# A change to a kernel

A Trainium2 kernel in raw Bass. Each change is traced through the code before it is run; then its result is given, and at the end why.

## The inputs

From the reference program:

~~~python
D_MODEL = 1024
BATCH = 1
SEQ = 256
DEPTH = 2
GRID_W = 64
CTX_LEN = 256
N_MOD = 9
NA_HEADS = 8
HEAD_DIM = 64
NA_WIDTH = NA_HEADS * HEAD_DIM
NA_KH = 8
NA_KW = 16
POOL_GROUPS = 4
POOL_CH = 128
POOL_WIDTH = POOL_GROUPS * POOL_CH
POOL_WINDOWS = (2, 4, 8, 16)
MIX_WIDTH = NA_WIDTH + POOL_WIDTH
IN_WIDTH = 3 * NA_WIDTH + POOL_WIDTH
D_FF = 2816
ROPE_THETA = 10000.0
ROPE_PAIRS = HEAD_DIM // 4
RMS_EPS = 1e-6
NEG_INF = -1e30
DEPTH_2 = 4
CHUNK = 64
N_MIXERS = 3
N_GLA = (DEPTH_2 + 2) // 3
N_MLA = (DEPTH_2 + 1) // 3
N_CONV = DEPTH_2 // 3
ALPHA = (2 * DEPTH_2) ** 0.25
BETA = (8 * DEPTH_2) ** -0.25
LN_EPS = 1e-5
PLE_DIM = 256
D_FF_2 = 4 * D_MODEL
MAX_OFFSET = 4096
GLA_HEADS = 4
GLA_DK = D_MODEL // 2 // GLA_HEADS
GLA_DV = D_MODEL // GLA_HEADS
GLA_GATE_RANK = 16
GLA_TAU = 16.0
GLA_HK = GLA_HEADS * GLA_DK
GLA_HV = GLA_HEADS * GLA_DV
GLA_SPLITS = [GLA_HK, 2 * GLA_HK, 2 * GLA_HK + GLA_HV, 2 * GLA_HK + GLA_HV + D_MODEL]
MLA_HEADS = 8
MLA_NOPE = 128
def setup_inputs(seed=0):
    out = dict(first_inputs(seed))
    for name, value in second_inputs(seed + 1).items():
        if name != "x":
            out[name + "_2"] = value
    return out
def setup_inputs(seed=0):
    import zlib
    import numpy as np
    out = dict(_drawn_inputs(seed))
    spreads = {}
    factors = {'b_mod': 3.867,
     'na_rpb': 8.0,
     'pool_scale': 3.437,
     'gla_b_gate_2': 7.887,
     'gla_norm_g_2': 8.0,
     'mla_q_norm_2': 8.0,
     'mla_kv_norm_2': 8.0}
    for name, (base, spread) in spreads.items():
        noise = np.random.default_rng([zlib.crc32(name.encode()), seed]).standard_normal(out[name].shape)
        drawn = base * np.exp(spread * noise) if base else spread * noise
        out[name] = __import__('jax').numpy.asarray(drawn.astype(out[name].dtype))
    for name, factor in factors.items():
        out[name] = (out[name] * factor).astype(out[name].dtype)
    return out
~~~

## The kernel

This version passes the check below. Parts that the changes do not touch are left out, as marked.

~~~python
from contextlib import ExitStack
import numpy as np
import concourse.bass as bass
from concourse import mybir
F32 = mybir.dt.float32
F32R = mybir.dt.float32r
I32 = mybir.dt.int32
ALU = mybir.AluOpType
ACT = mybir.ActivationFunctionType
AX = mybir.AxisListType
P = 128
D = 1024
DK = D // P
T = 256
TT = 2 * T
DEPTH = 2
DEPTH_2 = 4
N_MOD = 9
D_FF = 2816
FT = D_FF // P
GRID_W = 64
ROWS = T // GRID_W
NA_HEADS, HEAD_DIM, NA_KH, NA_KW = 8, 64, 8, 16
NA_WIDTH = NA_HEADS * HEAD_DIM
POOL_WINDOWS = (2, 4, 8, 16)
ROPE_PAIRS = HEAD_DIM // 4
NEG = -1e30
ALPHA = (2 * DEPTH_2) ** 0.25
CHUNK = 64
GLA_HEADS, GLA_DK, GLA_DV, GLA_RANK, GLA_TAU = 4, 128, 256, 16, 16.0
MLA_HEADS, MLA_NOPE, MLA_ROPE, MLA_V = 8, 128, 64, 128
MLA_SCALE = (MLA_NOPE + MLA_ROPE) ** -0.5
RMS_EPS, LN_EPS = 1e-6, 1e-5
EXPONENT_MAX = 80.0
RAW, CUT = 4, 2
SC = 256
MOD_SLOTS = N_MOD * D // SC
class Signal:
    def __init__(self, sem):
        self.sem, self.n = sem, 0
class Counts:
    def __init__(self, a, d, h=0, l=0, v=0, slot=0):
        self.a, self.d, self.h, self.l, self.v, self.slot = a, d, h, l, v, slot
class Place:
    def __init__(self):
        self.slot, self.side, self.mod_layer, self.mod_slot = 0, 0, 0, 0
        self.a_ready = None
        self.x_ready = None
SIGNALS = (
# ... lines 50 to 69 left out
        self.slot_used = Signal(sems["slot_used"])
        self.act_evicted = Signal(sems["act_evicted"])
        self.dve_evicted = Signal(sems["dve_evicted"])
# ... lines 73 to 82 left out
def constants():
# ... lines 84 to 104 left out
    def counts(length):
        t = np.arange(length)
        out = np.zeros((len(POOL_WINDOWS), length), np.float32)
        for g, w in enumerate(POOL_WINDOWS):
            out[g] = np.clip(t - w // 2 + w, 0, length) - np.clip(t - w // 2, 0, length)
        return np.broadcast_to((1.0 / out).astype(np.float32)[None], (P,) + out.shape).copy()
# ... lines 111 to 123 left out
    c["mla_freq"] = np.stack([np.tile(f, P // half), sign.astype(np.float32)], 1).astype(np.float32)
    c["eye"] = np.eye(P, dtype=np.float32)
    c["mod_sum"] = np.tile(np.eye(2, dtype=np.float32), (2, 1))
    return c
VECTORS = (
# ... lines 129 to 132 left out
COL = {}
for _name, _rows in VECTORS:
    COL[_name] = sum(r for _, r in VECTORS[:[n for n, _ in VECTORS].index(_name)])
N_COLS = sum(r for _, r in VECTORS)
def build(nc, A, out, upto=99):
    with ExitStack() as ctx:
        def sb(name, shape, dt=F32, scope=ctx):
            return scope.enter_context(nc.sbuf_tensor(name, shape, dt))
        sems = {n: ctx.enter_context(nc.semaphore(n)) for n in SIGNALS}
        landed = [ctx.enter_context(nc.semaphore(f"landed{i}")) for i in range(RAW)]
        side_sem = ctx.enter_context(nc.semaphore("side_loaded"))
        C = {n: nc.inline_tensor(v, "table_" + n) for n, v in constants().items()}
        xt = sb("xt", [P, DK, TT])
        a_hi = sb("a_hi", [P, DK, TT], F32R)
# ... lines 147 to 163 left out
        bank = [ctx.enter_context(nc.psum_tensor(f"bank{i}", [P, 512], F32)) for i in range(8)]
        Z = {}
# ... lines 166 to 185 left out
            bias = sb("bias", [P, 2, NA_HEADS, T], F32, h)
# ... lines 187 to 192 left out
        with ExitStack() as h:
# ... lines 194 to 196 left out
            L = sb("decay_sum", [P, GLA_HEADS, T], F32, h)
# ... lines 198 to 233 left out
            cb = sb("cb", [P, DK, T], F32, h)
            cc = sb("cc", [P, DK, T], F32, h)
            cu = sb("cu", [P, DK, T + 2], F32, h)
# ... lines 237 to 240 left out
        rpb_pad = nc.dram_tensor("rpb_pad", [DEPTH, NA_HEADS * (2 * NA_KH - 1), 127], F32)
        total = []
        def walk(who, e):
            S = Signals(sems)
# ... lines 245 to 250 left out
            def val(n, i, step):
                return n if i is None else i * step + n
            def part(flat, col, i, step, n):
                return flat[:, col:col + n] if i is None else flat[:, bass.ds(i * step + col, n)]
            def border():
                if pe or act or dve or pool:
                    for s in (S.act, S.dve, S.pe, S.pool, S.act_evicted, S.dve_evicted, S.hidden_hi, S.hidden_lo, S.mod_rows, S.mod_done):
                        if s.n and not (pe and s is S.pe):
                            e.wait_ge(s.sem, s.n)
                    if at.slot and not pe:
                        e.wait_ge(S.slot_used.sem, 2 * at.slot)
            def rep(times, body, peel=False):
                if times == 1 or peel:
                    body(None, 0)
                    times, start = times - 1, 1
                else:
                    start = 0
                if times == 1:
                    body(None, start)
                elif times and (pe or act or dve or sp):
                    with e.Fori(0, times) as i:
                        body(i, start)
            def load(n, i, step, src, kt=DK, width=SC, view=None):
                if not sp:
                    return
                dst = w_raw[:, n % RAW, 0:kt, 0:width] if view is None else view(w_raw[:, n % RAW, :, :])
                s = src()
                if n >= RAW:
                    count = val(2 * (n - RAW + 1), i, 2 * step)
                    if i is not None:
                        count = e.snap(count)
                    e.wait_ge(S.lo_ready.sem, count)
                e.dma_start(dst, s).then_inc(landed[n % RAW], 16)
# ... lines 284 to 298 left out
            def ahead(n, i, step):
                cut(n + CUT, i, step)
            def three(dst, hi, lo, rhs_hi, rhs_lo, start, stop):
                e.matmul(dst, hi, rhs_hi, start=start, stop=False)
                e.matmul(dst, hi, rhs_lo, start=False, stop=False)
                return e.matmul(dst, lo, rhs_hi, start=False, stop=stop)
# ... lines 305 to 326 left out
            def matrix(w):
                return w.rearrange("(k p) m -> p k m", p=P)
# ... lines 329 to 363 left out
            def mods_done(count):
                S.mod_rows.n += count
                S.mod_turned.n += count
                S.mod_done.n += 2 * count
                at.mod_slot += count
                if at.mod_slot == MOD_SLOTS:
                    at.mod_layer, at.mod_slot = at.mod_layer + 1, 0
            def mods(passes, per):
                def body(i, first):
                    for j in range(per):
                        mod_rows(at.slot + j, i, per, j, per)
                        if j:
                            mod_turn(i, j - 1, per)
                    mod_turn(i, per - 1, per)
                rep(passes, body)
                at.slot += passes * per
                mods_done(passes * per)
            def mod_vec(layer, chunk):
                o = (layer * N_MOD + chunk) * DK * 2
                return mod[:, o:o + 2 * DK].rearrange("p (k s) -> p k s", s=2)
            def gemm(w, kgs, pairs, per, rhs, evict, by, mod_per=0, first_col=0, sums=None, lag=(0, 0), between=None):
                ready, at.a_ready = at.a_ready, None
                each = len(kgs) + mod_per
                step = per * each
                base = by.n
                if dve and mod_per:
                    e.wait_ge(S.dve.sem, S.dve.n)
                last = (S.act_evicted.n, S.dve_evicted.n)
                if pe:
                    e.wait_ge(S.act_evicted.sem, last[0] - lag[0])
                    e.wait_ge(S.dve_evicted.sem, last[1] - lag[1])
                wm = matrix(w) if sp else None
                def body(i, start):
                    for p in range(start * per, (start + 1) * per):
                        n = at.slot + p * each
                        b = bank[2 * (p % 2):2 * (p % 2) + 2]
                        for g, (k0, kt) in enumerate(kgs):
                            if mod_per:
                                mod_rows(n, i, step, p * mod_per + g, per * mod_per)
                                n += 1
                            col = first_col + p * SC
                            load(n, i, step, lambda: wm[:, k0:k0 + kt, col:col + SC] if i is None
                                 else wm[:, k0:k0 + kt, bass.ds(e.snap(i * (per * SC) + col), SC)], kt)
                            if pe:
                                if g == 0 and p == 1 and i is None and lag != (0, 0):
                                    e.wait_ge(S.act_evicted.sem, last[0])
                                    e.wait_ge(S.dve_evicted.sem, last[1])
                                if g == 0 and (p >= 2 or i is not None):
                                    e.wait_ge(by.sem, val(base + 2 * (p - 1), i, 2 * per))
                                slot_products(n, i, step, kt, k0, rhs, b_ap(b), g == 0, g == len(kgs) - 1,
                                              ready if p == 0 and i is None else None)
                            if sums and g == 0 and p:
                                sums(p - 1)
                            ahead(n, i, step)
                            if mod_per:
                                mod_turn(i, p * mod_per + g, per * mod_per)
                            n += 1
                        evict(i, p, per, lambda m: val(2 * n - 1 + m, i, 2 * step), b)
                        if between:
                            next(between, None)
                width = rhs(0)[0].shape[-1]
                def b_ap(b):
                    return [x[:, 0:width] for x in b]
                rep(pairs // per, body, peel=ready is not None)
                if sums:
                    sums(pairs - 1)
                at.slot += pairs * each
                by.n += 2 * pairs
                if mod_per:
                    mods_done(mod_per * pairs)
            def hidden_at(flat, p, m, i, per, n):
                return part(flat, (2 * p + m) * n, i, 2 * per * n, n)
            def cut_hidden(i, p, per, n, base):
                for m in range(2):
                    if act:
                        e.wait_ge(S.dve_evicted.sem, val(base[0] + 2 * p + m + 1, i, 2 * per))
                        e.activation(hidden_at(h_hi_f, p, m, i, per, n), tmp_y[:, m, 0:n], ACT.Copy).then_inc(S.hidden_hi.sem, 1)
                for m in range(2):
                    if dve:
                        e.wait_ge(S.hidden_hi.sem, val(base[1] + 2 * p + m + 1, i, 2 * per))
                        e.tensor_tensor(hidden_at(h_lo_f, p, m, i, per, n), tmp_y[:, m, 0:n],
                                        hidden_at(h_hi_f, p, m, i, per, n).bitcast(F32), ALU.subtract).then_inc(S.hidden_lo.sem, 1)
# ... lines 446 to 500 left out
            def to_z(n, add=False):
                def evict(i, p, per, used, b):
                    for m in range(2):
                        dst = part(z_f, (2 * p + m) * TT, i, 2 * per * TT, n)
                        if act and not add:
                            e.wait_ge(S.slot_used.sem, used(m))
                            e.activation(dst, b[m][:, 0:n], ACT.Copy).then_inc(S.act_evicted.sem, 1)
                        if dve and add:
                            e.wait_ge(S.slot_used.sem, used(m))
                            e.tensor_tensor(dst, dst, b[m][:, 0:n], ALU.add).then_inc(S.dve_evicted.sem, 1)
                return evict
            def residual_to_z(i, p, per, used, b):
                if dve:
                    for m in range(2):
                        e.wait_ge(S.slot_used.sem, used(m))
                        c = (2 * p + m) * TT
                        e.scalar_tensor_tensor(out=part(z_f, c, i, 2 * per * TT, T), in0=part(xt_f, c, i, 2 * per * TT, T),
                                               scalar=ALPHA, in1=b[m][:, 0:T], op0=ALU.mult,
                                               op1=ALU.add).then_inc(S.dve_evicted.sem, 1)
            def copy_to(flat, width, n, scale=1.0, func=ACT.Copy):
                def evict(i, p, per, used, b):
                    if act:
                        for m in range(2):
                            e.wait_ge(S.slot_used.sem, used(m))
                            e.activation(part(flat, (2 * p + m) * width, i, 2 * per * width, n), b[m][:, 0:n],
                                         func, scale=scale).then_inc(S.act_evicted.sem, 1)
                return evict
            def a_op(n):
                return lambda k: (a_hi[:, k, 0:n], a_lo[:, k, 0:n])
            def token_major(w, first_col, slots, n, dst, between=None):
                tb = n // P
                wm = matrix(w) if sp else None
# ... lines 533 to 535 left out
                for s in range(slots):
                    nn = at.slot
                    load(nn, None, 0, lambda: wm[:, :, first_col + s * SC:first_col + (s + 1) * SC])
                    if pe:
# ... lines 540 to 542 left out
                        for t in range(tb):
                            for k in range(DK):
                                x_hi, x_lo = (x[:, k, t * P:t * P + P] for x in (a_hi, a_lo))
                                v_hi, v_lo = (x[:, nn % CUT, k, :] for x in (w_hi, w_lo))
                                mm = three(bank[s % 2 * tb + t][:, 0:SC], x_hi, x_lo, v_hi, v_lo, k == 0, k == DK - 1)
                        mm.then_inc(S.slot_used.sem, 2)
                    ahead(nn, None, 0)
                    if dve:
                        e.wait_ge(S.slot_used.sem, 2 * nn + 2)
                        for t in range(tb):
                            e.tensor_copy(dst(t, s), bank[s % 2 * tb + t][:, 0:SC]).then_inc(S.dve_evicted.sem, 1)
                    S.dve_evicted.n += tb
                    at.slot += 1
                    if between:
                        next(between, None)
            def column_sum(src, k, tiles, n, square, ready=None):
                if square:
                    if act:
                        if k >= 2:
                            e.wait_ge(S.pe.sem, S.pe.n - 1)
                        if ready:
                            e.wait_ge(ready[0].sem, ready[1])
                        e.activation(tmp_g[:, k % 2, 0:n], src(k), ACT.Square).then_inc(S.act.sem, 1)
                    S.act.n += 1
                if pe:
# ... lines 568 to 573 left out
                S.pe.n += 1
            def column_sums(src, tiles, n, square):
                for k in range(tiles):
                    column_sum(src, k, tiles, n, square)
            def z_sums(n, by, square):
                base = by.n
                def sums(p):
                    for m in range(2):
                        column_sum(lambda k: z[:, k, 0:n], 2 * p + m, DK, n, square, (by, base + 2 * p + m + 1))
                return sums
            def inverse_root(n, scale, eps):
                if act:
                    e.wait_ge(S.pe.sem, S.pe.n)
                    e.activation(r_tmp[:, 0:n], bank[6][:, 0:n], ACT.Sqrt, bias=stat[:, eps:eps + 1], scale=scale).then_inc(S.act.sem, 1)
                S.act.n += 1
                if dve:
                    e.wait_ge(S.act.sem, S.act.n)
                    e.reciprocal(r_tmp[:, 0:n], r_tmp[:, 0:n]).then_inc(S.dve.sem, 1)
                S.dve.n += 1
            def vec(name, row, n=1):
                return cols[:, COL[name] + row:COL[name] + row + n]
            def streams(n):
                return [(s, slice(s * T, s * T + T)) for s in range(n // T)]
            def factor(layer, g_row, chunk, add, times):
                if dve:
                    g = vec("norm_g", (layer * 6 + g_row) * DK, DK).unsqueeze(2).to_broadcast([P, DK, 2])
                    e.scalar_tensor_tensor(out=fac[:, :, :], in0=mod_vec(layer, chunk), scalar=add if add else times,
                                           in1=g, op0=ALU.add if add else ALU.mult, op1=ALU.mult).then_inc(S.dve.sem, 1)
                S.dve.n += 1
            def pre_norm(layer, g_row, chunk, n):
# ... lines 604 to 618 left out
                for j in range(len(tiles) + lag):
                    if j < len(tiles):
# ... lines 621 to 625 left out
                        if act:
                            e.wait_ge(S.dve.sem, S.dve.n)
                            e.activation(a_hi[:, k, c], z[:, k, c], ACT.Identity, bias=shift[:, k, s:s + 1]).then_inc(S.act.sem, 1)
                        S.act.n += 1
                        scaled[j] = S.act.n
# ... lines 631 to 640 left out
            def post_norm(layer, g_row, chunk, n, times):
# ... lines 642 to 648 left out
                for j in range(len(tiles) + 1):
# ... lines 650 to 653 left out
                    if dve and j:
                        k, s, c = tiles[j - 1]
                        e.wait_ge(S.dve.sem, base + max(2 * j - 2, 1))
                        e.tensor_tensor(xt[:, k, c], xt[:, k, c], z[:, k, c], ALU.add).then_inc(S.dve.sem, 1)
                S.dve.n += 2 * len(tiles)
                each = n // T
                at.x_ready = [min(base + 2 * ((k + 1) * each - 1) + 3, S.dve.n) for k in range(DK)]
            def hidden_ready(tiles):
                n = S.hidden_lo.n
                if pe:
                    e.wait_ge(S.hidden_lo.sem, n - 2)
                at.a_ready = {tiles - 2: (S.hidden_lo, n - 1), tiles - 1: (S.hidden_lo, n)}
# ... lines 666 to 672 left out
                    if dve:
                        e.wait_ge(S.act_evicted.sem, S.act_evicted.n)
                    kgs = [(k, min(DK, tiles - k)) for k in range(0, tiles, DK)]
                    rhs = (lambda k: (h_hi_f[:, k * n:k * n + n], h_lo_f[:, k * n:k * n + n]))
                    by = S.dve_evicted if j else S.act_evicted
                    gemm(w_d[t0 * P:(t0 + tiles) * P, :], kgs, 4, 4, rhs, to_z(n, add=j > 0), by, mod_per=0 if j else mod_down, lag=(0, 2),
                         sums=z_sums(n, by, True) if j == len(parts) - 1 else None)
                post_norm(layer, 4 * f + 1, 6 * f + 2, n, 0.5)
            def attention(units, v_of, p_buf, pt_buf, finish, vm):
                U = len(units)
                first = {"act": S.act.n, "dve": S.dve.n, "pe": S.pe.n}
                order = {"act": [], "dve": [], "pe": []}
                for t in range(U + 2):
                    if t < U:
                        order["pe"].append(("scores", t))
                        order["act"] += [("copy", t)] * (units[t]["biased"] < units[t]["keys"])
                        order["dve"] += [("bias", t)] * (units[t]["biased"] > 0) + [("max", t)]
                    if 0 <= t - 1 < U:
                        order["act"].append(("exp", t - 1))
                        order["dve"] += [("recip", t - 1), ("norm", t - 1)]
                        order["pe"].append(("turn", t - 1))
                    if 0 <= t - 2 < U:
                        order["dve"].append(("turned", t - 2))
                        if (t - 2) % 2:
                            order["pe"].append(("pv", t - 2))
                            if ((t - 2) // 2) % vm == vm - 1:
                                order["act"].append(("o_hi", t - 2))
                                order["dve"].append(("o_lo", t - 2))
                count = {step: (name, first[name] + j + 1) for name in order for j, step in enumerate(order[name])}
                signal = {"act": S.act, "dve": S.dve, "pe": S.pe}
                def after(kind, u):
                    if (kind, u) in count:
                        name, n = count[(kind, u)]
                        e.wait_ge(signal[name].sem, n)
                for kind, u in order.get(who, []):
                    x = units[u]
                    n, b = x["keys"], x["biased"]
                    pr, head = p_buf[:, u % 3, 0:n], u // 2
                    s_bank, t_bank, o_bank = bank[u % 2], bank[2 + u % 2], bank[4 + head // vm % 2]
                    top, den, inv = (stat[:, o + u % 2:o + u % 2 + 1] for o in (2, 4, 6))
                    if kind == "scores":
                        after("bias", u - 2)
                        after("copy", u - 2)
# ... lines 716 to 723 left out
                    elif kind == "bias":
                        after("scores", u)
                        after("copy", u)
                        after("turn", u - 3)
                        e.tensor_tensor(pr[:, 0:b], s_bank[:, 0:b], x["bias"], ALU.add).then_inc(S.dve.sem, 1)
                    elif kind == "max":
                        after("bias", u)
                        after("copy", u)
                        after("exp", u - 2)
                        e.tensor_reduce(top, pr, AX.X, ALU.max, negate=True).then_inc(S.dve.sem, 1)
                    elif kind == "exp":
                        after("max", u)
                        after("recip", u - 2)
                        e.activation(pr, pr, ACT.Exp, bias=top, accum_out=den).then_inc(S.act.sem, 1)
                    elif kind == "recip":
                        after("exp", u)
# ... lines 740 to 771 left out
                S.pe.n += len(order["pe"])
            def side_load(dst, src):
                if pool:
                    e.dma_start(dst, src).then_inc(side_sem, 16)
                at.side += 16
            def side_wait():
                e.wait_ge(side_sem, at.side)
            def begin():
# ... lines 780 to 817 left out
                if act:
                    e.wait_ge(S.dve.sem, S.dve.n)
                    e.activation(c_act[:, :, 0], vec("c", 0, DK), ACT.Silu).then_inc(S.act.sem, 1)
                    e.activation(c_act[:, :, 1], vec("c_ctx", 0, DK), ACT.Silu).then_inc(S.act.sem, 1)
                    e.wait_ge(S.act.sem, S.act.n + 2)
                S.act.n += 2
# ... lines 824 to 861 left out
            def rope_na():
                base_p, base_d = S.pe.n, S.dve.n
                for j in range(8):
                    b = bank[6 + j % 2][:, 0:T]
                    if pe:
                        if j >= 2:
                            e.wait_ge(S.dve.sem, base_d + 3 * (j - 1))
                        e.matmul(b, Z["na_swap"][:, :], qk[:, j, 0:T], start=True, stop=True).then_inc(S.pe.sem, 1)
                    if dve:
                        e.tensor_tensor(tmp_g[:, j % 2, 0:T], qk[:, j, 0:T], Z["na_cos"][:, :], ALU.mult).then_inc(S.dve.sem, 1)
                        e.wait_ge(S.pe.sem, base_p + j + 1)
                        e.tensor_tensor(tmp_y[:, j % 2, 0:T], b, Z["na_sin"][:, :], ALU.mult).then_inc(S.dve.sem, 1)
                        e.wait_ge(S.dve.sem, base_d + 3 * j + 2)
                        e.tensor_tensor(qk[:, j, 0:T], tmp_g[:, j % 2, 0:T], tmp_y[:, j % 2, 0:T], ALU.add).then_inc(S.dve.sem, 1)
                S.pe.n += 8
# ... lines 877 to 881 left out
                def step(op):
                    if pool:
                        op().then_inc(S.pool.sem, 1)
                        e.wait_ge(S.pool.sem, S.pool.n + 1)
                    S.pool.n += 1
# ... lines 887 to 926 left out
            def mix(layer, last):
# ... lines 928 to 995 left out
                post_norm(layer, 3, 5, n, 1.0)
            def e_border():
                if not pool:
                    border()
            def pe_wait_all():
                if pe:
                    e.wait_ge(S.dve.sem, S.dve.n)
            def cut_x():
                done = {}
                for k in range(DK):
                    if act:
                        if k == 0:
                            e.wait_ge(S.slot_used.sem, 2 * at.slot)
                        e.wait_ge(S.dve.sem, at.x_ready[k])
                        e.activation(a_hi[:, k, 0:T], xt[:, k, 0:T], ACT.Copy).then_inc(S.act.sem, 1)
# ... lines 1011 to 1017 left out
            def layer_norm(i, j, project=None):
# ... lines 1019 to 1035 left out
                for k in range(DK + 2):
                    if k < DK:
# ... lines 1038 to 1041 left out
                        if act:
                            e.wait_ge(S.dve.sem, S.dve.n)
                            e.activation(a_hi[:, k, 0:T], z[:, k, 0:T], ACT.Identity, bias=vec("ln_b_2", row + k)).then_inc(S.act.sem, 1)
                            e.activation(xt[:, k, 0:T], z[:, k, 0:T], ACT.Identity, bias=vec("ln_b_2", row + k)).then_inc(S.act.sem, 1)
                        S.act.n += 2
                        scaled[k] = S.act.n - 1
# ... lines 1048 to 1058 left out
            def mlp(i):
                base = Counts(a=S.act_evicted.n, d=S.dve_evicted.n, h=S.hidden_hi.n, l=S.hidden_lo.n)
                def squared_relu(i, p, per, used, b):
                    if act:
                        for m in range(2):
                            e.wait_ge(S.slot_used.sem, used(m))
                            e.wait_ge(S.dve_evicted.sem, val(base.d + 2 * p - 1 + m, i, 2 * per))
                            e.activation(tmp_g[:, m, 0:T], b[m][:, 0:T], ACT.Relu).then_inc(S.act_evicted.sem, 1)
# ... lines 1067 to 1080 left out
                gemm(A["mlp_w2_2"][i], [(8 * g, 8) for g in range(4)], 4, 4,
                     lambda k: (h_hi_f[:, k * T:k * T + T], h_lo_f[:, k * T:k * T + T]), residual_to_z, S.dve_evicted,
                     sums=z_sums(T, S.dve_evicted, False), lag=(2, 2))
            def wide_slot(src, kt, width, tiles):
                n = at.slot
                view = lambda t: t.rearrange("p k c -> p (k c)")[:, 0:kt * width].rearrange("p (k c) -> p k c", c=width)
                load(n, None, 0, lambda: src, view=view)
                if pe:
                    e.wait_ge(S.lo_ready.sem, 2 * n + 2)
                    hi, lo = view(w_hi[:, n % CUT, :, :]), view(w_lo[:, n % CUT, :, :])
                    for dst, ops in tiles:
                        for k in range(kt):
                            mm = three(dst, *ops(hi, lo, k), k == 0, k == kt - 1)
                    mm.then_inc(S.slot_used.sem, 2)
                ahead(n, None, 0)
                at.slot += 1
            p_in, p_hi, p_lo, pj = xt[:, 0:2, T:TT], a_hi[:, 0:2, T:TT], a_lo[:, 0:2, T:TT], z[:, :, T:TT]
            def ple_load(i):
                if pool:
                    side_wait()
                    border()
                side_load(p_in, A["p_2"][i, 0].rearrange("(b p) d -> p b d", p=P))
# ... lines 1103 to 1122 left out
            def ple_project(i):
                order = (4, 5, 7, 6)
                wide_slot(matrix(A["ple_w_proj_2"][i]), 2, D,
                          [(bank[order[m // 2]][:, (m % 2) * T:(m % 2) * T + T],
                            lambda hi, lo, k, m=m: (hi[:, k, m * P:m * P + P], lo[:, k, m * P:m * P + P], p_hi[:, k, :], p_lo[:, k, :]))
                           for m in range(8)])
                for j in range(4):
                    if act:
                        e.wait_ge(S.slot_used.sem, 2 * at.slot)
                        e.activation(pj[:, 2 * j:2 * j + 2, :], bank[order[j]][:, :].rearrange("p (m t) -> p m t", t=T),
                                     ACT.Copy).then_inc(S.act.sem, 1)
                S.act.n += 4
            def ple(i):
# ... lines 1136 to 1138 left out
                def gated(i, p, per, used, b):
                    for m in range(2):
                        if act:
                            e.wait_ge(S.slot_used.sem, used(m))
                            e.wait_ge(S.dve_evicted.sem, base.d + 2 * p - 1 + m)
                            e.activation(tmp_g[:, m, 0:T], b[m][:, 0:T], ACT.Sigmoid).then_inc(S.act_evicted.sem, 1)
                        if dve:
                            t = 2 * p + m
                            e.wait_ge(S.act_evicted.sem, base.a + t + 1)
                            e.tensor_tensor(tmp_y[:, m, 0:T], tmp_g[:, m, 0:T], pj[:, t, :], ALU.mult).then_inc(S.dve_evicted.sem, 1)
                            e.wait_ge(S.dve_evicted.sem, base.d + t + 1)
                            e.tensor_tensor(xt[:, t, 0:T], xt[:, t, 0:T], tmp_y[:, m, 0:T], ALU.add).then_inc(S.dve.sem, 1)
                gemm(A["ple_w_gate_2"][i], [(0, DK)], 4, 4, a_op(T), gated, S.act_evicted)
                S.dve_evicted.n += 8
                S.dve.n += 8
                at.x_ready = [base.v + k + 1 for k in range(DK)]
            def out_product(w):
                e_border()
                gemm(w, [(0, DK)], 4, 4, a_op(T), residual_to_z, S.dve_evicted, sums=z_sums(T, S.dve_evicted, False))
            def a_from(src, base_d):
                base_a = S.act.n
                for k in range(DK):
                    if act:
                        e.wait_ge(S.dve.sem, base_d + k + 1)
                        e.activation(a_hi[:, k, 0:T], src(k), ACT.Copy).then_inc(S.act.sem, 1)
                    if dve:
                        e.wait_ge(S.act.sem, base_a + k + 1)
                        e.tensor_tensor(a_lo[:, k, 0:T], src(k), a_hi[:, k, 0:T].bitcast(F32), ALU.subtract).then_inc(S.dve.sem, 1)
                S.act.n += DK
                S.dve.n += DK
            def one(name, op):
                mine, s = {"act": (act, S.act), "dve": (dve, S.dve)}[name]
                if mine:
                    op().then_inc(s.sem, 1)
                s.n += 1
                if act or dve:
                    e.wait_ge(s.sem, s.n)
            def gla(j):
                w = A["gla_w_in_2"][j]
                if pool:
                    side_wait()
                    border()
                side_load(w_glr[:, :, :], matrix(w)[:, :, 3 * D:3 * D + GLA_RANK])
                side_load(w_gate[:, :], A["gla_w_gate_up_2"][j])
# ... lines 1183 to 1187 left out
                def decays():
# ... lines 1189 to 1207 left out
                    if act:
                        e.wait_ge(S.pe.sem, S.pe.n)
                        for h in range(GLA_HEADS):
                            e.activation(e_l[:, h, :], bank[4 + h % 2][:, (h // 2) * T:(h // 2) * T + T], ACT.Identity,
                                         bias=vec("gla_b_gate_2", j * GLA_HEADS + h)).then_inc(S.act.sem, 1)
                    S.act.n += GLA_HEADS
                    if act or dve:
# ... lines 1215 to 1319 left out
                for h in range(GLA_HEADS):
# ... lines 1321 to 1324 left out
                    if pe:
                        e.wait_ge(S.act.sem, base_a + h + 1)
                        for et in range(2):
                            mm = e.matmul(bank[6 + h // 2][:, (h % 2) * T:(h % 2) * T + T], ones[:, :], tmp_g[:, h % 2, et * T:et * T + T],
# ... lines 1329 to 1337 left out
                S.act.n += 2
                if dve:
                    e.wait_ge(S.act.sem, S.act.n)
                one("dve", lambda: e.reciprocal(flat(e_neg), flat(e_neg)))
                base_d = S.dve.n
                for t in range(8):
                    h, et = divmod(t, 2)
                    if dve:
                        e.scalar_tensor_tensor(out=qg_kg(t), in0=bank[h][:, et * T:et * T + T], scalar=vec("gla_norm_g_2", j * 2 + et),
                                               in1=e_neg[:, h, :], op0=ALU.mult, op1=ALU.mult).then_inc(S.dve.sem, 1)
                for t in range(8):
                    if dve:
                        e.wait_ge(S.dve.sem, base_d + t + 1)
                        e.tensor_tensor(qg_kg(t), qg_kg(t), r_gate[:, t, :], ALU.mult).then_inc(S.dve.sem, 1)
                S.dve.n += 16
                a_from(qg_kg, base_d + 8)
                out_product(A["gla_w_out_2"][j])
            def qg_kg(t):
                return qg[:, t, :] if t < 4 else kg[:, t - 4, :]
            TWO_PI = (6.28125, 0.0019350051879882812, 3.019916050561733e-07)
            def mla_angles():
                if dve or act:
                    side_wait()
                one("dve", lambda: e.tensor_scalar(ang[:, 0, :], pos_i[:, :], freq[:, 0:1], None, ALU.mult))
                for dst, quarter in ((cos_m, 0.25), (sin_m, 0.0)):
                    r = ang[:, 1, :]
                    one("dve", lambda: e.tensor_scalar(r, ang[:, 0, :], 1.0 / (2 * np.pi), quarter, ALU.mult, ALU.add))
                    one("dve", lambda: e.tensor_copy(pos_i[:, :], r))
                    one("dve", lambda: e.scalar_tensor_tensor(out=r, in0=pos_i[:, :], scalar=-TWO_PI[0], in1=ang[:, 0, :], op0=ALU.mult, op1=ALU.add))
                    one("dve", lambda: e.scalar_tensor_tensor(out=r, in0=pos_i[:, :], scalar=-TWO_PI[1], in1=r, op0=ALU.mult, op1=ALU.add))
                    one("dve", lambda: e.scalar_tensor_tensor(out=r, in0=pos_i[:, :], scalar=-TWO_PI[2], in1=r, op0=ALU.mult, op1=ALU.add))
# ... lines 1369 to 1374 left out
            def mla(j):
# ... lines 1376 to 1392 left out
                if act:
                    e.wait_ge(S.slot_used.sem, 2 * at.slot)
                    e.activation(kr[64:128, 0, :], bank[4][64:128, 0:T], ACT.Copy).then_inc(S.act.sem, 1)
                    e.activation(kr[64:96, 1, :], bank[4][96:128, 0:T], ACT.Copy).then_inc(S.act.sem, 1)
# ... lines 1397 to 1422 left out
                for half in range(2):
# ... lines 1424 to 1431 left out
                    for h in range(4):
                        hh = half * 4 + h
                        if act:
                            e.wait_ge(S.slot_used.sem, 2 * at.slot)
                            e.activation(qn[:, hh, :], bank[h][:, 0:T], ACT.Copy, scale=MLA_SCALE).then_inc(S.act.sem, 1)
                            e.activation(qr[64:128, hh, :], bank[h][64:128, T:TT], ACT.Copy, scale=MLA_SCALE).then_inc(S.act.sem, 1)
# ... lines 1438 to 1444 left out
                for half in range(2):
# ... lines 1446 to 1452 left out
                    for h in range(4):
                        if act:
                            e.wait_ge(S.slot_used.sem, 2 * at.slot)
                            e.activation(kn[:, half * 4 + h, :], bank[h][:, 0:T], ACT.Copy).then_inc(S.act.sem, 1)
                    S.act.n += 4
                    for t in range(2):
                        if dve:
                            e.wait_ge(S.slot_used.sem, 2 * at.slot)
                            e.tensor_copy(v_m[:, t, half * 512:half * 512 + 512], bank[4 + t][:, :]).then_inc(S.dve.sem, 1)
                    S.dve.n += 2
# ... lines 1463 to 1465 left out
                one("dve", lambda: e.tensor_tensor(qr[low, :, :], qr[low, :, :], bc(cos_m), ALU.mult))
                one("dve", lambda: e.tensor_tensor(qs[low, :, :], qs[low, :, :], bc(sin_m), ALU.mult))
                one("dve", lambda: e.tensor_tensor(qr[low, :, :], qr[low, :, :], qs[low, :, :], ALU.add))
                one("dve", lambda: e.tensor_tensor(kr[low, 0, :], kr[low, 0, :], cos_m[low, :], ALU.mult))
                one("dve", lambda: e.tensor_tensor(kr[low, 1, :], kr[low, 1, :], sin_m[low, :], ALU.mult))
                one("dve", lambda: e.tensor_tensor(kr[low, 0, :], kr[low, 0, :], kr[low, 1, :], ALU.add))
                pe_wait_all()
                units = []
                for h in range(MLA_HEADS):
                    for q in range(2):
                        tok = slice(q * P, q * P + P)
                        units.append(dict(head=h, q=q, keys=T, biased=T, bias=mask_m[:, q, :],
                                          scores=[(qn[:, h, tok], kn[:, h, :]), (qr[low, h, tok], kr[low, 0, :])]))
                attention(units, lambda x, kb: (v_m[:, kb, x["head"] * MLA_V:(x["head"] + 1) * MLA_V], 0),
                          prob_m, probT_m, lambda x, buf: buf[:, x["head"], 0:T], 1)
                out_product(A["mla_w_out_2"][j])
            def conv(j):
                w = A["conv_w_in_2"][j]
                flat = lambda t: t[:].rearrange("p a t -> p (a t)")
                cu_f = flat(cu)
                if dve:
                    e.memset(cu[:, :, 0:2], 0.0).then_inc(S.dve.sem, 1)
                S.dve.n += 1
                gemm(w, [(0, DK)], 4, 4, a_op(T), copy_to(flat(cb), T, T), S.act_evicted)
                gemm(w, [(0, DK)], 4, 4, a_op(T), copy_to(flat(cc), T, T), S.act_evicted, first_col=D)
                ready = S.act_evicted.n
                def times_c(i, p, per, used, b):
                    if dve:
                        e.wait_ge(S.act_evicted.sem, ready)
                        for m in range(2):
                            e.wait_ge(S.slot_used.sem, used(m))
                            t = 2 * p + m
                            e.tensor_tensor(cu[:, t, 2:T + 2], cc[:, t, :], b[m][:, 0:T], ALU.mult).then_inc(S.dve_evicted.sem, 1)
                gemm(w, [(0, DK)], 4, 4, a_op(T), times_c, S.dve_evicted, first_col=2 * D)
                border()
                base = S.dve.n
                for tap in range(3):
                    for k in range(DK):
                        x, f = cu[:, k, tap:tap + T], vec("conv_w_2", tap * DK + k)
                        if dve:
                            if tap == 0:
                                e.tensor_scalar(cc[:, k, :], x, f, None, ALU.mult).then_inc(S.dve.sem, 1)
                            else:
                                e.wait_ge(S.dve.sem, base + (tap - 1) * DK + k + 1)
                                e.scalar_tensor_tensor(out=cc[:, k, :], in0=x, scalar=f, in1=cc[:, k, :], op0=ALU.mult,
                                                       op1=ALU.add).then_inc(S.dve.sem, 1)
                for k in range(DK):
                    if dve:
                        e.wait_ge(S.dve.sem, base + 2 * DK + k + 1)
                        e.tensor_tensor(cc[:, k, :], cc[:, k, :], cb[:, k, :], ALU.mult).then_inc(S.dve.sem, 1)
                S.dve.n += 4 * DK
                a_from(lambda k: cc[:, k, :], base + 3 * DK)
                out_product(A["conv_w_out_2"][j])
            def finish():
                border()
                base_p, base_d = S.pe.n, S.dve.n
                for j, (b, k4) in enumerate((b, k4) for b in range(2) for k4 in range(2)):
                    if pe:
                        for k in range(4):
                            mm = e.transpose(bank[j][:, k * P:k * P + P], xt[:, k4 * 4 + k, b * P:b * P + P], eye[:, :])
                        mm.then_inc(S.pe.sem, 1)
                    if dve:
                        e.wait_ge(S.pe.sem, base_p + j + 1)
                        e.tensor_copy(o_tok[:, b, k4 * 512:k4 * 512 + 512], bank[j][:, :]).then_inc(S.dve.sem, 1)
                S.pe.n += 4
                S.dve.n += 4
                if sp:
                    for b in range(2):
                        e.wait_ge(S.dve.sem, base_d + 2 * b + 2)
                        e.dma_start(out[0, b * P:(b + 1) * P, :], o_tok[:, b, :]).then_inc(S.stored.sem, 16)
                    e.wait_ge(S.stored.sem, 32)
# ... lines 1537 to 1567 left out
            def _(eng):
                walk("sp", eng)
            @block.tensor
            def _(eng):
                walk("pe", eng)
            @block.scalar
            def _(eng):
                walk("act", eng)
            @block.vector
            def _(eng):
                walk("dve", eng)
            @block.gpsimd
            def _(eng):
                walk("pool", eng)
INPUTS = (
# ... lines 1583 to 1587 left out
def kernel(**inputs):
# ... lines 1589 to 1592 left out
    for name in INPUTS:
        a = np.ascontiguousarray(inputs[name])
        arrays[f"in_{name}"] = a
        A[name] = nc.dram_tensor(f"in_{name}", a.shape, mybir.dt.from_np(a.dtype), kind="ExternalInput").ap()
    out = nc.dram_tensor("out", (1, T, D), F32, kind="ExternalOutput").ap()
# ... lines 1598 to 1601 left out
~~~

## The check

Each version is built for the chip and then run in the instruction-level simulator with its race detector on. The run must end, and the outputs must be finite and agree with the reference within bounds. A version can fail by a data race, a semaphore race, a deadlock, NaN or inf, wrong values, a read of memory that it has not written, or a refusal by the build. The simulator fills memory that was never written with NaN and refuses most reads of bytes that still belong to an earlier tile.

## Change 1, to the kernel above

~~~diff
--- before.py
+++ after.py
@@ -685,8 +685,6 @@
                 for t in range(U + 2):
                     if t < U:
                         order["pe"].append(("scores", t))
-                        order["act"] += [("copy", t)] * (units[t]["biased"] < units[t]["keys"])
-                        order["dve"] += [("bias", t)] * (units[t]["biased"] > 0) + [("max", t)]
                     if 0 <= t - 1 < U:
                         order["act"].append(("exp", t - 1))
                         order["dve"] += [("recip", t - 1), ("norm", t - 1)]
@@ -695,9 +693,12 @@
                         order["dve"].append(("turned", t - 2))
                         if (t - 2) % 2:
                             order["pe"].append(("pv", t - 2))
-                            if ((t - 2) // 2) % vm == vm - 1:
-                                order["act"].append(("o_hi", t - 2))
-                                order["dve"].append(("o_lo", t - 2))
+                    if t < U:
+                        order["act"] += [("copy", t)] * (units[t]["biased"] < units[t]["keys"])
+                        order["dve"] += [("bias", t)] * (units[t]["biased"] > 0) + [("max", t)]
+                    if 0 <= t - 2 < U and (t - 2) % 2 and ((t - 2) // 2) % vm == vm - 1:
+                        order["act"].append(("o_hi", t - 2))
+                        order["dve"].append(("o_lo", t - 2))
                 count = {step: (name, first[name] + j + 1) for name in order for j, step in enumerate(order[name])}
                 signal = {"act": S.act, "dve": S.dve, "pe": S.pe}
                 def after(kind, u):
@@ -1153,17 +1154,21 @@
                 S.dve.n += 8
                 at.x_ready = [base.v + k + 1 for k in range(DK)]
             def out_product(w):
-                e_border()
+                if act or dve:
+                    border()
                 gemm(w, [(0, DK)], 4, 4, a_op(T), residual_to_z, S.dve_evicted, sums=z_sums(T, S.dve_evicted, False))
-            def a_from(src, base_d):
-                base_a = S.act.n
+            def a_from(src, made):
+                base_a, base_d = S.act.n, S.dve.n
                 for k in range(DK):
                     if act:
-                        e.wait_ge(S.dve.sem, base_d + k + 1)
+                        if k == 0:
+                            e.wait_ge(S.slot_used.sem, 2 * at.slot)
+                        e.wait_ge(S.dve.sem, made(k))
                         e.activation(a_hi[:, k, 0:T], src(k), ACT.Copy).then_inc(S.act.sem, 1)
                     if dve:
                         e.wait_ge(S.act.sem, base_a + k + 1)
                         e.tensor_tensor(a_lo[:, k, 0:T], src(k), a_hi[:, k, 0:T].bitcast(F32), ALU.subtract).then_inc(S.dve.sem, 1)
+                at.a_ready = {k: (S.dve, base_d + k + 1) for k in range(DK)}
                 S.act.n += DK
                 S.dve.n += DK
             def one(name, op):
@@ -1350,7 +1355,7 @@
                         e.wait_ge(S.dve.sem, base_d + t + 1)
                         e.tensor_tensor(qg_kg(t), qg_kg(t), r_gate[:, t, :], ALU.mult).then_inc(S.dve.sem, 1)
                 S.dve.n += 16
-                a_from(qg_kg, base_d + 8)
+                a_from(qg_kg, lambda k: base_d + 8 + k + 1)
                 out_product(A["gla_w_out_2"][j])
             def qg_kg(t):
                 return qg[:, t, :] if t < 4 else kg[:, t - 4, :]
@@ -1478,6 +1483,7 @@
                                           scores=[(qn[:, h, tok], kn[:, h, :]), (qr[low, h, tok], kr[low, 0, :])]))
                 attention(units, lambda x, kb: (v_m[:, kb, x["head"] * MLA_V:(x["head"] + 1) * MLA_V], 0),
                           prob_m, probT_m, lambda x, buf: buf[:, x["head"], 0:T], 1)
+                e_border()
                 out_product(A["mla_w_out_2"][j])
             def conv(j):
                 w = A["conv_w_in_2"][j]
@@ -1496,25 +1502,26 @@
                             e.wait_ge(S.slot_used.sem, used(m))
                             t = 2 * p + m
                             e.tensor_tensor(cu[:, t, 2:T + 2], cc[:, t, :], b[m][:, 0:T], ALU.mult).then_inc(S.dve_evicted.sem, 1)
-                gemm(w, [(0, DK)], 4, 4, a_op(T), times_c, S.dve_evicted, first_col=2 * D)
-                border()
-                base = S.dve.n
-                for tap in range(3):
+                base, out_of = S.dve.n, S.dve_evicted.n
+                def taps():
                     for k in range(DK):
-                        x, f = cu[:, k, tap:tap + T], vec("conv_w_2", tap * DK + k)
-                        if dve:
-                            if tap == 0:
+                        for tap in range(3):
+                            x, f = cu[:, k, tap:tap + T], vec("conv_w_2", tap * DK + k)
+                            if dve and tap == 0:
+                                e.wait_ge(S.dve_evicted.sem, out_of + k + 1)
                                 e.tensor_scalar(cc[:, k, :], x, f, None, ALU.mult).then_inc(S.dve.sem, 1)
-                            else:
-                                e.wait_ge(S.dve.sem, base + (tap - 1) * DK + k + 1)
+                            elif dve:
+                                e.wait_ge(S.dve.sem, base + 4 * k + tap)
                                 e.scalar_tensor_tensor(out=cc[:, k, :], in0=x, scalar=f, in1=cc[:, k, :], op0=ALU.mult,
                                                        op1=ALU.add).then_inc(S.dve.sem, 1)
-                for k in range(DK):
-                    if dve:
-                        e.wait_ge(S.dve.sem, base + 2 * DK + k + 1)
-                        e.tensor_tensor(cc[:, k, :], cc[:, k, :], cb[:, k, :], ALU.mult).then_inc(S.dve.sem, 1)
+                        if dve:
+                            e.wait_ge(S.dve.sem, base + 4 * k + 3)
+                            e.tensor_tensor(cc[:, k, :], cc[:, k, :], cb[:, k, :], ALU.mult).then_inc(S.dve.sem, 1)
+                        if k % 2:
+                            yield
+                gemm(w, [(0, DK)], 4, 4, a_op(T), times_c, S.dve_evicted, first_col=2 * D, between=taps())
                 S.dve.n += 4 * DK
-                a_from(lambda k: cc[:, k, :], base + 3 * DK)
+                a_from(lambda k: cc[:, k, :], lambda k: base + 4 * k + 4)
                 out_product(A["conv_w_out_2"][j])
             def finish():
                 border()
~~~

### Trace

1. Hunks in order.
 - `attention`: `copy(t)`, `bias(t)`, `max(t)` move behind `exp/recip/norm(t-1)` and `turned(t-2)`. `o_hi`/`o_lo` stay last. Touches S.act and S.dve counts, p_buf, stat, banks 0-5.
 - `out_product`: `e_border()` becomes a border for act and dve only, so PE loses its waits.
 - `a_from`: takes `made(k)`, adds a `slot_used` wait on act, and sets `at.a_ready` on S.dve. Touches a_hi, a_lo.
 - `gla`: passes `base_d + 8 + k + 1`.
 - `mla`: gains `e_border()` before `out_product`.
 - `conv`: the taps become a generator run through `between`, per k instead of per tap, and `border()` goes. Touches cu, cc, cb, S.dve, S.dve_evicted.

2. Attention order, by hand.
 - t=0: PE scores0; act copy0 if any; dve bias0, max0.
 - t=1: PE scores1, turn0; act exp0, copy1; dve recip0, norm0, bias1, max1.
 - t=2: PE scores2, turn1; act exp1, copy2; dve recip1, norm1, turned0, bias2, max2.
 - t=3: PE scores3, turn2, pv1; act exp2, copy3 if any, then o_hi1 for vm = 1; dve recip2, norm2, turned1, bias3, max3, and o_lo1 for vm = 1.
 - Last trips (t=U, U+1): no scores, copy, bias or max. Act has exp(U-1) then o_hi, and dve ends with turned and o_lo.

3. Can this order form a cycle? PE scores(t) waits for `after("bias", u - 2)` and copy(u-2), issued two trips earlier. exp(t-1) waits for max(t-1), which is in the previous trip on dve. recip(t-1) waits for exp(t-1), which heads act's trip t. turned(t-2) needs the PE turn(t-2), placed in PE's trip t-1 behind norm(t-2), itself in dve's trip t-1. bias(t) needs scores(t) and `after("turn", u - 3)`. PE issues scores(t) first in its trip, so it does not depend on the later dve work of trip t. Every edge goes backward in trips or forward inside one trip; the printed waits have no cycle.

4. Buffers under the new order. `top` uses column u%2: max(t) overwrites what exp(t-2) read, and `after("exp", u - 2)` covers it. `den`: exp waits for `after("recip", u - 2)`. The p_buf slot u%3 is freed by turn(u-3), waited for by bias. Counts come from `enumerate(order[name])`, so they follow the new order by themselves.

5. Does turned(t-2) lose an order it used to inherit from bias(t)? Bias(t) used to stand before it and implied scores(t), hence pv(t-3). The turned, norm and pv waits are left out (lines 740 to 771). For a probT buffer reused two heads later, turned(u) on an even u needs pv(u-3), in PE's trip u-1, while turn(u) is in PE's trip u+1. Waiting for turn(u) already implies it, since MATMULs complete in program order. The buffer layout is not printed, so no fault can be rested there.

6. PE without its border in gla. The gemm writes banks 0-3 and `column_sum` writes bank 6. Banks 0-3 were last read by dve in `in0=bank[h][:, et * T:et * T + T]`, counts base_d+1..base_d+8. `S.dve.n += 16` precedes `a_from`, so its base is base_d+16 and a_ready[0] is S.dve ≥ base_d+17. That lies past all eight bank reads and all eight gate products. The activations that produced `e_neg` are covered by the dve line `e.wait_ge(S.act.sem, S.act.n)` before the reciprocal; PE inherits it through S.dve, so banks 6 and 7 are free too.

7. Operands. PE at k needs a_hi[k] and a_lo[k]. a_lo[k] is incremented after dve waited for `base_a + k + 1`, which is a_hi[k]; PE waits for `base_d + k + 1`. The dictionary has the same form as in `hidden_ready`: k to (signal, count). `slot_products` is left out, but it already consumes this form. `pairs // per` is 1, so `rep` runs `body(None, 0)` and ready reaches p=0. In `gemm`, `ready, at.a_ready = at.a_ready, None` clears it afterwards.

8. May a_hi be overwritten while PE still reads it? The new `e.wait_ge(S.slot_used.sem, 2 * at.slot)` on act covers all earlier products. The dve write of a_lo waits for act's a_hi, so it inherits that. Those products finish without any later act step: their cuts were issued inside the earlier gemms. No deadlock arises here.

9. gla count: made(k) = base_d+8+k+1 is the second-loop product t=k, the value waited for before. For mla, `e_border()` restores PE's waits; act and dve only wait twice on values already reached.

10. Conv generator. The third gemm has four p trips, each calling `next(between, None)` after `evict`. First call: k=0,1. Second: 2,3. Third: 4,5. Fourth: 6,7, yielding after k=7 with all work done. At p=0 dve has issued times_c for t=0,1 (evicted out_of+1, +2); k=0 waits out_of+1 and k=1 waits out_of+2. At p=3, k=7 waits out_of+8. All are earlier in the same queue, so none hangs.

11. Counts per k: tap 0 makes base+4k+1; tap 1 waits base+4k+1 and makes +2; tap 2 waits +2 and makes +3; the product waits `base + 4 * k + 3` and makes +4. Middle k=4: base+17..base+20, and made(4) is base+20. Last k=7: base+32, equal to `S.dve.n += 4 * DK`. The ahead cuts between them use `lo_ready`, and times_c uses S.dve_evicted, so nothing printed in that gemm also advances S.dve.

12. Data in conv. Tap 0 writes cc[k], which times_c read; the out_of+k+1 wait orders it. Taps read cu[k] columns 0 to T+1, only row k, so rows not yet made are not touched. cb was written by act before the `ready` value that dve waits for in times_c.

13. The removed border also waited for S.dve ≥ base, which includes `e.memset(cu[:, :, 0:2], 0.0)`. Tap 0 reads columns 0 and 1. Is that read ordered? No wait on S.dve ≥ base stands before tap 0 of k=0. The wait that does stand is S.dve_evicted ≥ out_of+1, incremented on completion by a times_c instruction behind the memset in the same queue. The Trainium skill's VectorE page warns that a read right behind its writer without a semaphore can be stale, and says a semaphore or one intervening DVE op removes it. It also calls the queue strict FIFO. Here many DVE ops and a completion wait intervene, so the memset has finished. What remains is whether the race detector credits a later instruction's different semaphore. The printed code leans on engine order likewise: `layer_norm` sets `scaled[k] = S.act.n - 1`, before the xt write.

14. Conv's out_product on PE: banks 0-3 were read by times_c, and gemm waits in full for `S.dve_evicted` with lag (0, 0). Bank 6 was read by earlier statistics, behind the layer norm whose results the first conv gemm needed. z is written by dve behind its own border. All new operands are ordinary SBUF reads of shapes used before.

15. Weighing. No cycle, miscount or open bank was found. The riskiest new access is tap 0's read of the memset columns, closed by `e.wait_ge(S.dve_evicted.sem, out_of + k + 1)` through DVE queue order. Second is the unseen turned wait. The forecast is a pass, with a data race as the remaining risk.

Verdict before the run: it passes the check (chance of passing: 82 in 100).

### Result

The version passed the check.

## Why change 1 passed

A near version failed with a data race:

~~~text
RaceCondition: Single-core race (core 0)
READ(a_hi) without proper synchronization with prior op WRITE(a_hi) which is Activation instruction #1558, but this READ is only synchronized with Activation instructions through #1557.
Prior Instruction I-22508 : ACT Activation wait:S[pe]>=366 out=[dt.float32r@a_hi_set+3584:[[4096, 128], [1, 256]]] in=[dt.float32@bank5_set:[[512, 128], [1, 256]], 0, 1, 0] func=ActivationFunctionType.Copy  update:S[act]++1
[cut]
~~~

From that version to this one:

~~~diff
--- before.py
+++ after.py
@@ -1484,4 +1484,5 @@
                 attention(units, lambda x, kb: (v_m[:, kb, x["head"] * MLA_V:(x["head"] + 1) * MLA_V], 0),
                           prob_m, probT_m, lambda x, buf: buf[:, x["head"], 0:T], 1)
+                e_border()
                 out_product(A["mla_w_out_2"][j])
             def conv(j):
~~~

`out_product` now gives only act and dve a border (`if act or dve:` before `border()`), so PE needs its order from elsewhere. In `gla` and `conv`, `a_from` supplies it through `at.a_ready`, one `S.dve` count per k. `mla` does not call `a_from`. Its `a_op(T)` operand is a_hi and a_lo, made by attention's `o_hi` and `o_lo`. With no `a_ready`, PE in `gemm` waits at its start only on `act_evicted` and `dve_evicted`, which are not the counters of those writes. The added `e_border()` makes PE wait for `S.act` and `S.dve` in full.

The near version lacked only that line. Its message names an ACT Copy into a_hi at element 3584, read from bank5. With 4096 elements per partition and TT = 512, 3584 is k = 7. Head 7 with vm = 1 uses `bank[4 + head // vm % 2]`, bank5. So the write is the last head's `o_hi`, #1558, while the reader was ordered only through #1557. The cut message does not name the reader; it is likely a PE matmul of `out_product`, because act and dve kept their border.

The deciding rule is in the message: a read of what Activation wrote must be synchronised with Activation instructions through that write, here through #1558. Before the change, `e_border()` inside `out_product` gave PE this wait.

The trace in hindsight. The forecast was right. Step 9 decided it in one clause, "`e_border()` restores PE's waits", without saying that `mla` leaves `at.a_ready` unset or which a_hi write is at stake; step 15 then ranked the conv memset as riskiest. Step 13 has no support for "The printed code leans on engine order likewise": `scaled[k] = S.act.n - 1` is the count of the a_hi activation itself, the first of the two, and the lines that wait for it are left out. Step 13 also credits the VectorE page with calling the queue strict FIFO; the TensorE and PSUM pages say that. The pass settles for the checker the doubt about the memset columns and the unseen `turned` wait; it settles neither for the chip. Step 5 rested on left-out attention lines, and steps 7 and 8 partly on the unseen `slot_products` and `cut`.

To carry over. When a shared helper drops one engine's full wait in favour of per-tile readiness, check every caller: one that sets no readiness needs that engine ordered after the operand's last writes, here by `e_border()`.
